# A change to a kernel

A Trainium2 kernel in raw Bass. Each change is traced through the code before it is run; then its result is given, and at the end why.

## The inputs

From the reference program:

~~~python
D_MODEL = 1024
BATCH = 1
SEQ = 512
DEPTH = 1
CHUNK = 64
Q_BLOCK = 128
SB_WIDTH = D_MODEL // 2
SB_HEAD_DIM = 64
SB_HEADS = SB_WIDTH // SB_HEAD_DIM
ML_WIDTH = D_MODEL - SB_WIDTH
ML_HEADS = 4
ML_HEAD_DIM = ML_WIDTH // ML_HEADS
MIX_WIDTH = SB_WIDTH + ML_WIDTH
CONV_WIDTH = 4
IN_SIZES = (SB_WIDTH, SB_WIDTH, SB_WIDTH, 2 * ML_WIDTH, ML_WIDTH, ML_WIDTH, ML_HEADS, ML_HEADS)
IN_WIDTH = 3 * SB_WIDTH + 4 * ML_WIDTH + 2 * ML_HEADS
PEER_HEADS = 8
PEER_NKEYS = 128
PEER_EXPERTS = PEER_NKEYS * PEER_NKEYS
PEER_TOPK = 16
PEER_QDIM = 256
PEER_HALF = PEER_QDIM // 2
PEER_TOKEN_BLOCK = 128
N_MOD = 6
EPS = 1e-6
DEPTH_2 = 2
N_META = 16
EPS_2 = 1e-5
N_A_LAYERS = DEPTH_2 // 2
N_B_LAYERS = DEPTH_2 - N_A_LAYERS
DIFF_HEAD_DIM = 64
DIFF_HEADS = D_MODEL // (2 * DIFF_HEAD_DIM)
DIFF_V_DIM = 2 * DIFF_HEAD_DIM
ROPE_THETA = 500000.0
ROT_DIM = DIFF_HEAD_DIM // 4
MLA_HEADS = D_MODEL // 64
MLA_NOPE = 64
MLA_ROPE = 32
MLA_V = 64
Q_LORA = 3 * D_MODEL // 8
CONV_W = 3
def setup_inputs(seed=0):
    out = dict(first_inputs(seed))
    for name, value in second_inputs(seed + 1).items():
        if name != "x":
            out[name + "_2"] = value
    return out
def setup_inputs(seed=0):
    import zlib
    import numpy as np
    out = dict(_drawn_inputs(seed))
    spreads = {}
    factors = {'g_norm1': 3.521,
     'b_igate': 64.0,
     'g_q_sb': 5.896,
     'g_k_sb': 5.667,
     'g_out_sb': 3.327,
     'g_out_ml': 4.29,
     'a_lambda_q1_2': 8.0,
     'a_sub_norm_2': 3.963,
     'kv_norm_2': 8.0,
     'kv_a_norm_2': 8.0,
     'b_attn_norm_2': 8.0,
     'b_q_a_norm_2': 8.0,
     'ffn_norm_2': 3.373,
     'ffn_conv_b_2': 8.0,
     'final_norm_2': 8.071}
    for name, (base, spread) in spreads.items():
        noise = np.random.default_rng([zlib.crc32(name.encode()), seed]).standard_normal(out[name].shape)
        drawn = base * np.exp(spread * noise) if base else spread * noise
        out[name] = __import__('jax').numpy.asarray(drawn.astype(out[name].dtype))
    for name, factor in factors.items():
        out[name] = (out[name] * factor).astype(out[name].dtype)
    return out
~~~

## The kernel

This version passes the check below. Parts that the changes do not touch are left out, as marked.

~~~python
from contextlib import ExitStack
import math
import numpy as np
import concourse.bass as bass
from concourse import mybir
F32 = mybir.dt.float32
F32R = mybir.dt.float32r
U32 = mybir.dt.uint32
BF16 = mybir.dt.bfloat16
ALU = mybir.AluOpType
ACT = mybir.ActivationFunctionType
AX = mybir.AxisListType.X
P = 128
D = 1024
DC = D // P
# ... lines 16 to 33 left out
KR_ROPE = 3 * QK_TILES + 3
# ... lines 35 to 37 left out
ROPE_STEPS = 2 + PER_ROPE
# ... lines 39 to 42 left out
D_FF = 2816
FC = D_FF // P
CONV2 = 3
CHUNK = 64
EPS1, EPS2 = 1e-6, 1e-5
LAM_INIT = 0.8 - 0.6 * math.exp(-0.3 * 0)
BIG = 1e30
LOWEST = -3.0e38
SLOT = 1024
RING = 4
STAGES = [("qk_sb", 2), ("v_sb", 1), ("qk_ml", 2), ("v_ml", 1),
          ("o_ml", 1),
          ("w_out", 2), ("peer_q", 4), ("experts_u", 16), ("experts", 48), ("v_diff", 2), ("qk_diff", 4), ("o_diff", 2),
          ("ffn0", 12), ("mla", 4), ("o_mla", 2), ("ffn1", 12)]
TURN = {}
_t = 0
for _n, _k in STAGES:
    TURN[_n] = _t
    _t += _k
TURNS = _t
FFN_PARTS = (6, 6, 6, 4)
FFN_FIRST = (0, 6, 12, 18)
LIVE = 12
HALVES = 2 * RING
PASS_UNITS = 12
PRODUCTS = ("A11", "A22", "S1", "A12", "S2", "S4", "S3")
SUMS = ("S3", "S1", "S2", "S4")
KEPT = ("A11", "S1", "S2", "S3")
def ffn_units():
# ... lines 72 to 78 stand in the diff
        units += [("S4", f), ("S3", f)]
        for _ in range(behind):
            units.append(("out", out))
            out += 1
    units.append(("A22", FC - 1))
    for o in range(out, DC * FC // 4):
        units.append(("out", o))
    return units
FFN_UNITS = ffn_units()
NUNITS = len(FFN_UNITS)
UNIT = {u: m for m, u in enumerate(FFN_UNITS)}
OUT_SLOTS = DC * FC // 8
TAIL_SLOT = 3 * PASS_UNITS // 2
RING_SLOTS = 2 * FC + OUT_SLOTS - TAIL_SLOT
ADDS = len(FFN_PARTS) * DC
LATER = NUNITS - RING_SLOTS
VEC = {}
VECS = [("b_ada", 6 * DC), ("g_norm1", DC), ("conv_w", DC * CONV1), ("g_q_sb", 1), ("g_k_sb", 1),
        ("g_out_sb", 4), ("g_out_ml", 4), ("g_norm2", DC), ("b_igate", 1), ("b_fgate", 1),
        ("w_gates", DC * 36), ("a_attn_norm", DC), ("lambdas", 4), ("a_sub_norm", 1), ("kv_norm", DC),
        ("kv_a_norm", KVC), ("b_attn_norm", DC), ("b_q_a_norm", QC), ("ffn_norm", 2 * DC),
        ("ffn_conv_w", 2 * FC * CONV2), ("ffn_conv_b", 2 * FC), ("final_norm", DC), ("eps", 2)]
NVEC = 0
for _n, _k in VECS:
    VEC[_n] = NVEC
    NVEC += _k
# ... lines 105 to 129 left out
class Norm:
# ... lines 131 to 135 left out
    def __init__(self, groups, tokens, bank=None, merged=None):
# ... lines 137 to 148 left out
        self.rooted = Norm.groups
# ... lines 150 to 159 left out
def build(nc, c_d, ada_d, stream, ffn_out_d, consts_d, vecs_d, tables_d, x_d, keys_d, u_rows, v_rows, chunks_d, act_d, gates_d, out_d):
    with ExitStack() as ctx:
# ... lines 162 to 209 left out
        def col(name, i=0, rows=P):
            return vec[0:rows, VEC[name] + i:VEC[name] + i + 1]
# ... lines 212 to 359 left out
        def part_of(f):
            return next(p for p in reversed(range(len(FFN_PARTS))) if f >= FFN_FIRST[p])
        def gated_at(f):
            p = part_of(f)
            return p % 2 * (LIVE // 2) + f - FFN_FIRST[p]
        def half_of(w, m):
            return w[:, m % HALVES // 2, m % 2 * BANK:(m % 2 + 1) * BANK]
        def out_block(o, i):
            p = o // PASS_UNITS
            n = 4 * (o - p * PASS_UNITS) + i
            return p, n // FFN_PARTS[p], n % FFN_PARTS[p]
        def out_unit(p, t):
            n = FFN_PARTS[p]
            return UNIT["out", p * PASS_UNITS + (t * n + n - 1) // 4]
        def outs_within(first, end):
            return [(p, t) for p in range(len(FFN_PARTS)) for t in range(DC) if first <= out_unit(p, t) < end]
# ... lines 376 to 385 left out
        def raw_half(k, m):
            kind, i = FFN_UNITS[m]
            if kind in ("S2", "S4"):
                return s_sum[k][kind == "S4"]
            if kind == "S3":
                return s_sum[k][2 + i % 2]
            if kind == "S1":
                return ring[:, (2 * i + 1) % RING, 0:BANK]
            if kind == "out":
                q = i // 2
                src = out_raw[k][out_buffer(q)] if q < TAIL_SLOT else ring[:, (2 * FC + q - TAIL_SLOT) % RING, :]
                return src[:, i % 2 * BANK:(i % 2 + 1) * BANK]
            s = (2 * i + (kind == "A22")) % RING
            return ring[:, s, BANK:] if kind in ("A12", "A22") else ring[:, s, 0:BANK]
# ... lines 400 to 407 left out
        def sb_seen(g, s):
            qs = [q for q in SB_QUERIES[g] if q >= s]
            first = SB_SLOTS[g].index((s, qs[0]))
            step = qs[1] - qs[0] if len(qs) == 2 else 1
            return first, len(qs), slice(qs[0], qs[-1] + 1, step)
# ... lines 413 to 439 left out
        slot_used = sem("slot_used")
# ... lines 441 to 449 left out
        rstd_ready = sem("rstd_ready")
# ... lines 451 to 542 left out
        silu_high = sem("silu_high")
# ... lines 544 to 548 left out
        joined = sem("joined")
# ... lines 550 to 582 left out
        s_lat = Split(n_lat)
# ... lines 584 to 598 left out
        def wait(eng, s, value):
            if not isinstance(value, int) or value > 0:
                eng.wait_ge(s, value)
        def turns(eng, n, body):
# ... lines 603 to 605 left out
            elif n > 2:
# ... lines 607 to 610 left out
        def norm_sums(pe, n, lhsT, only=None):
# ... lines 612 to 632 left out
        def norm_root(act, n, g, scale, eps):
# ... lines 634 to 637 left out
            act.activation(r if n.T == SEQ else split(r), ms_psum(n, gi), ACT.Ln,
                           bias=col("eps", eps), scale=scale).then_inc(ln_done, 1)
            act.wait_ge(ln_done, gi + 1)
            act.activation(r, r, ACT.Exp, scale=-0.5).then_inc(rstd_ready, 1)
# ... lines 642 to 646 left out
        def merged_add(dve, n, k):
            total = sq_sums[0 if n is n_diff else 1]
            dve.wait_ge(sq_ready, n.q0 + k + 1)
            if k > 1:
                dve.wait_ge(sq_added, n.a0 + k - 1)
            other = total if k > 1 else sq2[:, (n.q0 + k - 1) % 2, :]
            dve.tensor_tensor(total, sq2[:, (n.q0 + k) % 2, :], other, ALU.add).then_inc(sq_added, 1)
# ... lines 654 to 662 left out
        def scaled_low(dve, sp, c, gain, high=h_hi, low=h_lo):
            dve.wait_ge(h_hi_ready, sp.q0 + c + 1)
            dve.scalar_tensor_tensor(low[:, c, :], x[:, c, :], gain, high[:, c, :], ALU.mult, ALU.subtract)\
                .then_inc(h_split, 1)
        def norm_rstd(act, n, src, scale, eps, ready=None, behind=None):
            k = 0
            for g in range(len(n.chunks) + 1):
# ... lines 670 to 673 left out
                if g:
                    norm_root(act, n, g - 1, scale, eps)
                    if behind is not None:
                        behind(g - 1)
        def exp_log(act):
            act.preload_act_table_set("natural_log_exp_and_others")
        def norm_apply(dve, n, src, gain, dst, only=None):
            for g, group in enumerate(n.chunks):
# ... lines 682 to 684 left out
                dve.wait_ge(rstd_ready, gi + 1)
# ... lines 686 to 689 left out
        def split_normed(dve, sp, src, gain, shift=None):
# ... lines 691 to 693 left out
            dve.wait_ge(rstd_ready, gi + 1)
# ... lines 695 to 747 left out
        def span(eng, lo, hi, body):
# ... lines 749 to 753 left out
            elif hi > lo:
# ... lines 755 to 767 left out
                eng.wait_ge(slot_used, used(MLA_TURN, ROPE_SLOT + t // 2))
            else:
                eng.wait_ge(head_made, 6 + t // 2 + 1)
        def value_made(eng, i):
            if i % 5 == 4:
                eng.wait_ge(slot_used, used(MLA_TURN, V_SLOT + i // 5))
            else:
                eng.wait_ge(head_made, 8 + 4 * (i // 5) + i % 5 + 1)
        def query_made(eng, pr):
            if pr % 2:
                eng.wait_ge(slot_used, used(MLA_TURN, Q_SLOT + pr // 2))
            else:
                eng.wait_ge(head_made, 16 + pr // 2 + 1)
        def query_pair(pr):
            return (3 + pr) % 4
        def value_rows(i):
            b = i % 5
            return (0, META) if b == 0 else (META + (b - 1) * P, META + b * P)
        def unit0(k):
            return TURN[f"ffn{k}"] * RING + k * LATER
        def y_count(k, c):
            return k * 3 * (DC // 2) + 3 * (c // 2) + c % 2 + 1
        def t_count(k, j, i):
            return k * 5 * (DC // 2) + 5 * j + i + 1
        def ring_loads(k, j):
            return 16 * (TURN[f"ffn{k}"] + j // RING + 1)
# ... lines 794 to 799 stand in the diff
            kind, i = FFN_UNITS[m]
            if kind in SUMS:
                eng.wait_ge(s_added, s_count(k, kind, i))
            elif kind == "out" and i // 2 < TAIL_SLOT:
                eng.wait_ge(out_in[out_buffer(i // 2)], out_loads(k, i // 2))
            else:
                j = 2 * FC + i // 2 - TAIL_SLOT if kind == "out" else 2 * i + (kind == "A22")
                eng.wait_ge(slot_loaded[j % RING], ring_loads(k, j))
        block = ctx.enter_context(nc.Block())
        @block.sync
        def _(sp):
            for s in range(RING):
                if s == 2:
                    sp.dma_start(const[:, 0:P], consts_d[:, 0:P]).then_inc(x_in, 16)
                    sp.dma_start(vec[:, :], vecs_d).then_inc(const_in, 16)
                    sp.wait_ge(ada_in[3], 16)
                sp.dma_start(ring[:, s, :], stream[s]).then_inc(slot_loaded[s], 16)
            def load_turns(first, end):
                with sp.Fori(first, end) as i:
                    for s in range(RING):
                        sp.wait_ge(lo_ready, i * RING + (s + 1 - RING + ahead(first)))
                        sp.dma_start(ring[:, s, :], stream[bass.ds(i * RING + s, 1), :, :]
                                     .rearrange("o p n -> (o p) n")).then_inc(slot_loaded[s], 16)
            def released(j):
                if j >= 2 * FC:
                    return UNIT["out", 2 * (TAIL_SLOT + j - 2 * FC) + 1] + 1
                return UNIT[("A12", "A22")[j % 2], j // 2] + 1
            def load_ring(k, j):
                if j < RING:
                    sp.wait_ge(lo_ready, used(ffn_behind(k), j))
                else:
                    sp.wait_ge(lo_ready, unit0(k) + released(j - RING))
                    if j < 2 * FC + RING:
                        sp.wait_ge(s_added, s_count(k, "S4", (j - RING) // 2))
                sp.dma_start(ring[:, j % RING, :], stream[TURN[f"ffn{k}"] * RING + j]).then_inc(slot_loaded[j % RING], 16)
            def load_out(k, q):
                if q == 0:
                    sp.wait_ge(slot_used, used(ffn_behind(k), RING - 1))
                elif q == PASS_UNITS + 1:
                    sp.wait_ge(slot_used, unit0(k) + UNIT["out", 2 * PASS_UNITS - 1] + 1)
                else:
                    before = q - 1 if q <= PASS_UNITS else q - 2
                    sp.wait_ge(lo_ready, unit0(k) + UNIT["out", 2 * before + 1] + 1)
                sp.dma_start(out_raw[k][out_buffer(q)], ffn_out_d[k * TAIL_SLOT + q])\
                    .then_inc(out_in[out_buffer(q)], 16)
            def load_ffn(k):
                taken = 0
                load_ring(k, 0)
                for f in range(FC):
                    load_ring(k, 2 * f + 1)
                    load_ring(k, 2 * f + 2)
                    while taken < TAIL_SLOT and UNIT["out", 2 * taken] < UNIT["S3", f] + 2:
                        load_out(k, taken)
                        taken += 1
                for q in range(taken, TAIL_SLOT):
                    load_out(k, q)
                for j in range(2 * FC + 1, RING_SLOTS):
# ... lines 857 to 859 left out
            for s in range(RING):
                sp.wait_ge(lo_ready, unit0(0) + released(2 * FC + s))
# ... lines 862 to 865 left out
        def _(pe):
# ... lines 867 to 875 left out
            def tile1(name, turn, s, bank, between=None):
                split_wait(pe, name, turn, s)
                for c in range(DC):
# ... lines 879 to 881 left out
                    if between is not None:
                        between(c)
            def first_tiles(name, sp, part, between=None):
                for s in range(2):
                    split_wait(pe, name, TURN[name], s)
                for c in range(DC):
# ... lines 888 to 892 left out
                    if between is not None:
                        between(c)
# ... lines 895 to 999 left out
            for h in range(SB_HEADS):
# ... lines 1001 to 1013 left out
                elif h <= ML_HEADS:
# ... lines 1015 to 1020 left out
                elif h % 2:
# ... lines 1022 to 1037 left out
            for h in range(ML_HEADS):
# ... lines 1039 to 1044 left out
                elif h >= 2:
# ... lines 1046 to 1102 left out
            def tile_u(name, turn, s, bank, between=None):
                split_wait(pe, name, turn, s)
                for c in range(DC):
# ... lines 1106 to 1108 left out
                    if between is not None:
                        between(c)
            def early_tile(j, s, between=None):
                wait(pe, gelu_done, j * RING + (s - 1))
                tile_u("experts_u", j + TURN["experts_u"], s, 4 + s % 2, between=between)
# ... lines 1114 to 1178 left out
            for c in range(DC):
                for b in range(TB):
                    if b:
                        pe.wait_ge(y_kept, 2 * b)
                    elif T_BANKS[c] not in (4, 5):
# ... lines 1184 to 1194 left out
            def tile2(name, turn, s, pair, src=(h_hi, h_lo), spans=((0, HALF), (HALF, L)), between=None):
                split_wait(pe, name, turn, s)
                for c in range(DC):
                    if between and c == 3:
                        between()
# ... lines 1200 to 1217 left out
            def project(t):
                if t == 0:
                    pe.wait_ge(v_taken, 4)
                elif t == 1:
                    pe.wait_ge(v_taken, 10)
                elif t == 2:
# ... lines 1224 to 1226 left out
                tile2("qk_diff", TURN["qk_diff"] + t // RING, t % RING, qk_tile(t)[1],
                      between=(lambda: rotate(t - 1)) if t in (1, 2) else None)
# ... lines 1229 to 1235 left out
            def values(half):
                for s in range(RING):
# ... lines 1238 to 1255 left out
                    if half == 0 and s == 2:
                        pe.wait_ge(rstd_ready, n_diff.rooted)
# ... lines 1258 to 1346 left out
            for u in range(n + 3):
# ... lines 1348 to 1351 left out
                elif h == D_LAST and b == 1:
# ... lines 1353 to 1371 left out
            def ffn(k, n, sp):
                halves = FFN_HALVES[k]
                width = halves[0][1] - halves[0][0]
                U0, C0, F0 = unit0(k), k * len(KEPT) * FC, k * FC
# ... lines 1376 to 1387 left out
                    pe.wait_ge(h_split, sp.q0 + 2 * j + 1)
                def odd(j):
                    pe.wait_ge(h_split, sp.q0 + 2 * j + 2)
                def mixed_halves(j):
                    pe.wait_ge(t_made, t_count(k, j, 4))
                def combined(i):
                    return lambda j: (t_hi[k][j][:, i, 0:width], t_lo[k][j][:, i, 0:width])
                def out_part(m, o):
                    w = half_of(w_hi, m), half_of(w_lo, m)
                    for i in range(4):
                        p, t, j = out_block(o, i)
                        f = FFN_FIRST[p] + j
                        if t == 0:
                            pe.wait_ge(gated_split, F0 + f + 1)
                        if j == 0:
                            if p == 0 and t < 2:
                                pe.wait_ge(ln_done, n.rooted)
                                pe.wait_ge(o_added, k * DC + DC)
                            else:
                                pe.wait_ge(ffn_added, added(k, p, t) - 2)
                        g = gated_hi[k][gated_at(f)], gated_lo[k][gated_at(f)]
                        for q, (u, v) in enumerate(three(g, (w[0][:, i * P:(i + 1) * P], w[1][:, i * P:(i + 1) * P]))):
                            for b, (lo, hi) in enumerate(((META, L),) if k else halves):
                                last = pe.matmul(ps[:, 2 * (t % 2) + b, 0:hi - lo], u, v[:, lo:hi], start=j == 0 and q == 0,
                                                 stop=j == FFN_PARTS[p] - 1 and q == 2)
                    last.then_inc(slot_used, 1)
# ... lines 1414 to 1426 stand in the diff
                        product(m, bank_a(f), combined(1), mixed_halves, False, False)
                    elif kind == "S4":
                        pe.wait_ge(p_kept, C0 + 4 * f + 2)
                        product(m, BANK_C, lambda j: tokens(2 * j + 1, 1), odd, False, True)
                    elif kind == "S3":
                        pe.wait_ge(p_kept, C0 + 4 * f + 3)
                        product(m, bank_a(f), combined(0), mixed_halves, False, False)
                    elif kind == "A22":
                        pe.wait_ge(p_kept, C0 + 4 * f + 4)
                        product(m, bank_a(f), combined(2), mixed_halves, False, True)
                    else:
                        out_part(m, f)
                    if m == UNIT["S2", 0]:
                        merged_sum(pe, n)
            ffn(0, n_ffn0, s_ffn0)
            def latent_sum(c):
                if c == 5:
                    pe.wait_ge(ffn_added, ADDS)
                    merged_sum(pe, n_lat)
            def latent_slot(k):
                split_wait(pe, "mla", MLA_TURN + k // RING, k % RING)
            first_tiles("mla", s_lat, lambda s, c, pair: part2(s, c, 2 + pair), latent_sum)
            tile2("mla", MLA_TURN, 2, 0)
            pe.wait_ge(h_split, s_hq.done)
            pe.wait_ge(lat_taken, 1)
            tile2("mla", MLA_TURN, 3, 2, (hq_hi, hq_lo))
            pe.wait_ge(ln_done, n_lat.rooted)
# ... lines 1454 to 1464 left out
            for pr in range(HEAD_PAIRS):
                if pr == 0:
                    pe.wait_ge(rope_step, 3 * QK_TILES + 2)
                elif pr == 1:
                    pe.wait_ge(ln_done, n_ckv.rooted)
                elif pr == 2:
                    pe.wait_ge(lat_taken, 6)
                elif pr == 3:
                    pe.wait_ge(ln_done, n_cq.rooted)
# ... lines 1474 to 1510 left out
            for pr in range(HEAD_PAIRS):
                if pr == 0:
                    pe.wait_ge(vm_taken, 8)
                elif pr in (1, 2):
                    pe.wait_ge(rope_step, KR_ROPE + ROPE_STEPS * (pr + 1) + 2)
                elif pr == 3:
# ... lines 1517 to 1587 left out
        def _(act):
# ... lines 1589 to 1617 left out
            act.activation(i_row, ps[0:4, 4, :], ACT.Identity, bias=col("b_igate", 0, 4)).then_inc(gates_taken, 1)
# ... lines 1619 to 1624 left out
            for name, n in (("qk_sb", 8), ("v_sb", 4), ("qk_ml", 8), ("v_ml", 4), ("o_ml", 4)):
# ... lines 1626 to 1629 left out
                for t in range(n):
# ... lines 1631 to 1637 left out
                    elif name == "qk_ml" and t < TB:
# ... lines 1639 to 1815 left out
            for g in range(groups):
                step, n = g // 4, 2 * g
                if g % 4 == 0:
                    wait(act, g_saved[step % 2], 16 * (step // 2))
                if g + 1 < groups:
                    scale_hot(g + 1)
                for k in (n, n + 1):
                    if k % DC == DC - 1:
                        early_gelu(G_TURN + step // RING, step % RING)
                    act.wait_ge(g_made, k + 1)
                    act.activation(g_stage[step % 2][:, :, BATCH * (k % DC):BATCH * (k % DC + 1)],
                                   ps[:, k % 4, :].rearrange("p (t i) -> p i t", i=NKEYS), ACT.Copy).then_inc(g_kept, 1)
                if g % 4 == 3:
                    act.wait_ge(g_kept, n + 2)
                    act.dma_start(gates_d[:, step, :], g_stage[step % 2].rearrange("p i t -> p (i t)"))\
                        .then_inc(g_saved[step % 2], 16)
# ... lines 1832 to 1900 left out
            for c in range(DC):
                scaled_high(act, s_diff, c, col("a_attn_norm", c), (y_added, c + 1))
# ... lines 1903 to 1906 left out
            def v_copy(dst, half, done, taken, banks, scales=None):
                act.wait_ge(slot_used, done)
                for b in range(5):
                    r = META if b == 0 else P
                    to, src = dst[0:r, b, half * BANK:(half + 1) * BANK], ps[0:r, banks(b), :]
                    if scales is None:
                        act.activation(to, src, ACT.Copy).then_inc(taken, 1)
                    else:
                        act.activation(to, src, ACT.Identity, scale=scales[0:r, b:b + 1]).then_inc(taken, 1)
# ... lines 1916 to 1992 left out
            def out_chunks(name, k, n, sp):
                (lo1, hi1), (lo2, hi2) = FFN_HALVES[k]
                width = hi1 - lo1
                def chunk(c):
# ... lines 1997 to 2001 left out
                    act.activation(y, x[:, c, lo1:hi2], ACT.Identity, scale=col("ffn_norm", DC * k + c)).then_inc(tokens_made, 1)
                    act.wait_ge(tokens_made, y_count(k, c))
                    if c % 2 == 0:
                        act.activation(h_hi[:, c, lo1:hi1], y[:, 0:width], ACT.Copy)
                        act.wait_ge(t_made, t_count(k, j, 0))
                        act.activation(h_hi[:, c, lo2:hi2], ffn_t1[:, 0:width], ACT.Copy).then_inc(h_hi_ready, 1)
                    else:
                        act.activation(h_hi[:, c, lo1:hi2], y, ACT.Copy).then_inc(h_hi_ready, 1)
                        act.wait_ge(t_made, t_count(k, j, 3))
                        act.activation(t_hi[k][j][:, :, 0:width], ffn_w[:, :, 0:width], ACT.Copy).then_inc(tokens_made, 1)
                    merged_square(act, n, c, (o_added, k * DC + c + 1))
                for t in range(DC):
                    if t:
                        chunk(t - 1)
                    if t < RING:
                        split_next(act, name, 0, t)
                    elif t < DC - 1:
                        half_high(k, 2 * (t - RING))
                        half_high(k, 2 * (t - RING) + 1)
                chunk(DC - 1)
                half_high(k, HALVES - 2)
                half_high(k, HALVES - 1)
            out_chunks("o_diff", 0, n_ffn0, s_ffn0)
            def ffn(k, n, after):
                (lo1, hi1), (lo2, hi2) = FFN_HALVES[k]
                width, first = hi1 - lo1, META if k else 0
# ... lines 2028 to 2040 stand in the diff
                    w = VEC["ffn_conv_w"] + FC * CONV2 * k + CONV2 * f
                    act.wait_ge(a_taken, F0 + f + 1)
                    wait(act, gated_split, F0 + f - 1)
                    act.activation(u_ffn[:, f % 2, first:], a_pad[:, f % 2, first:L], ACT.Identity,
                                   bias=col("ffn_conv_b", FC * k + f), scale=vec[:, w:w + 1]).then_inc(fconv_step, 1)
                def silu(f):
                    u = u_ffn[:, f % 2, first:]
                    act.wait_ge(fconv_step, 4 * F0 + 4 * f + 3)
# ... lines 2049 to 2055 stand in the diff
                        .then_inc(silu_high, 1)
                def chunk(t):
                    ready = ffn_added, added(k, len(FFN_PARTS) - 1, t)
                    if k == 0:
                        scaled_high(act, s_lat, t, col("kv_norm", t), ready)
                    merged_square(act, after, t, ready)
                last = FC - 1
                taken = 0
                for m, (kind, f) in enumerate(FFN_UNITS):
                    act.wait_ge(slot_used, U0 + m + 1)
                    if kind in KEPT:
                        keep_product(kind, f)
                    if m == UNIT["S2", 0]:
# ... lines 2069 to 2078 stand in the diff
                        half_high(k, m + HALVES)
                    elif k == 0 and m >= NUNITS - 5 and (m - NUNITS) % 2:
# ... lines 2081 to 2087 stand in the diff
                    chunk(t)
                exp_log(act)
            ffn(0, n_ffn0, n_lat)
            act.wait_ge(ffn_added, ADDS)
            act.dma_start(table, tables_d[:, 1, :]).then_inc(tables_in, 16)
            for c in range(DC):
                scaled_high(act, s_hq, c, col("b_attn_norm", c), (ffn_added, ADDS), hq_hi)
            norm_root(act, n_lat, 0, 1.0 / D, 1)
            def next_slots(first, end):
                for k in range(first, end):
                    split_next(act, "mla", k // RING, k % RING)
            def high_latent(n, src, dst, chunks):
                act.wait_ge(normed, n.done)
                for c in range(chunks):
                    act.activation(dst[:, c, :], src[:, c, :], ACT.Copy).then_inc(h_hi_ready, 1)
            next_slots(0, 2)
            act.wait_ge(lat_taken, 2)
            norm_rstd(act, n_ckv, lambda c: ckv[:, c, :], 1.0 / KV_LORA, 1)
            next_slots(2, 4)
            high_latent(n_ckv, ckv, ckv_hi, KVC)
            next_slots(4, 5)
            act.wait_ge(lat_taken, 6)
            norm_rstd(act, n_cq, lambda c: cq[:, c, :], 1.0 / Q_LORA, 1)
            next_slots(5, 6)
            for pr in range(HEAD_PAIRS):
                if pr == 4:
# ... lines 2114 to 2139 left out
            def m_meta(step):
                if step == 0:
                    act.wait_ge(meta_step, DIFF_META_STEPS + 2)
                    act.activation(pmm[0:META, :, :], pmm[0:META, :, :], ACT.Exp, scale=scale).then_inc(meta_act, 1)
                elif step == 1:
# ... lines 2145 to 2147 left out
                elif step == 2:
# ... lines 2149 to 2230 left out
        def _(dve):
# ... lines 2232 to 2272 left out
            def qk_normed(g):
                norm_apply(dve, n_qk, lambda c: qk[:, c, :], lambda c: col("g_q_sb" if c < 4 else "g_k_sb"),
                           lambda c: qk[:, c, :], g)
            for c in range(DC):
                dve.wait_ge(win_taken, 12 + c + 1)
                wait(dve, conv_step, CONV1 * c)
                for j in range(CONV1):
                    src = conv_in[:, c, j:j + SEQ]
                    w = col("conv_w", CONV1 * c + j)
# ... lines 2282 to 2342 left out
            def y_normed(g):
                norm_apply(dve, n_ysb, lambda c: mixed[:, c, :], lambda c: col("g_out_sb", c), lambda c: mixed[:, c, :], g)
# ... lines 2345 to 2381 left out
            def ml_gated(c):
                gi = n_yml.g0 + c
                dve.wait_ge(rstd_ready, gi + 1)
                y = mixed[:, 4 + c, :]
                dve.scalar_tensor_tensor(y, y, col("g_out_ml", c), rstd1[:, gi % 2, :], ALU.mult, ALU.mult)\
# ... lines 2387 to 2430 left out
            def after(back=1):
                dve.wait_ge(route, steps[0] - (back - 1))
            grid = [P, PEER_HEADS, TOPK, TOPK]
            def finish_gates(b):
# ... lines 2435 to 2437 left out
                after()
                end(dve.reciprocal(sums[:, 1, :], sums[:, 0, :]))
                after()
# ... lines 2441 to 2444 left out
            def route_block(b):
# ... lines 2446 to 2451 left out
                after()
# ... lines 2453 to 2455 left out
                after()
# ... lines 2457 to 2459 left out
                after()
# ... lines 2461 to 2463 left out
                after()
# ... lines 2465 to 2467 left out
                after()
# ... lines 2469 to 2476 left out
                after()
# ... lines 2478 to 2480 left out
                after()
# ... lines 2482 to 2484 left out
                after()
# ... lines 2486 to 2488 left out
                after()
# ... lines 2490 to 2492 left out
                after()
# ... lines 2494 to 2496 left out
                after()
                end(dve.tensor_copy(gate_sum[b % 2][:, 0, :], top[:, :, 0]))
                after()
# ... lines 2500 to 2504 left out
                after()
# ... lines 2506 to 2510 left out
                for t in range(2):
                    after()
# ... lines 2513 to 2515 left out
                    after()
                    end(dve.tensor_tensor(onehot, onehot, halves[:, :, t, :].unsqueeze(2).broadcast_to(grid),
                                          ALU.mult))
                    after()
                    last = dve.tensor_reduce(to[:, t, :], flat, AX, ALU.add)
                    end(last)
                if b == 0:
                    after()
# ... lines 2524 to 2561 left out
            def take_rows(count):
                for _ in range(count):
# ... lines 2564 to 2577 left out
                    elif s == 0:
# ... lines 2579 to 2639 left out
            def diff_low(c):
                scaled_low(dve, s_diff, c, col("a_attn_norm", c))
# ... lines 2642 to 2645 left out
            for c in range(5, DC):
                y_add(c)
                merged_add(dve, n_diff, c - 4)
            for c in range(2, DC):
                diff_low(c)
                if c + 2 < DC:
                    merged_add(dve, n_diff, c + 2)
# ... lines 2653 to 2656 left out
            def rope(dst, raw, rotated, tmp, cos, sin, step, step0):
                dve.tensor_tensor(dst, raw, cos, ALU.mult).then_inc(step, 1)
                dve.tensor_tensor(split(tmp), rotated, split(sin), ALU.mult).then_inc(step, 1)
                rope_sum(dst, tmp, step, step0)
            def rope_sum(dst, tmp, step, step0):
                dve.wait_ge(step, step0 + 2)
                dve.tensor_tensor(dst, dst, tmp, ALU.add).then_inc(step, 1)
            dve.wait_ge(tables_in, 16)
            dve.wait_ge(rstd_ready, n_diff.rooted)
# ... lines 2666 to 2757 left out
            for c in range(8):
                gi = n_sub.g0 + c
                dve.wait_ge(rstd_ready, gi + 1)
# ... lines 2761 to 2763 left out
                dve.scalar_tensor_tensor(o_d[:, c, :], o_d[:, c, :], col("a_sub_norm"), r, ALU.mult, ALU.mult)\
# ... lines 2765 to 2768 left out
            def weight_sums(k, f):
                a, s1, (s2, s4) = ring[:, 2 * f % RING, :], raw_half(k, UNIT["S1", f]), s_sum[k][0:2]
                dve.wait_ge(slot_loaded[2 * f % RING], ring_loads(k, 2 * f))
                dve.wait_ge(slot_loaded[(2 * f + 1) % RING], ring_loads(k, 2 * f + 1))
                dve.tensor_tensor(raw_half(k, UNIT["S3", f]), a[:, 0:BANK], s1, ALU.add).then_inc(s_added, 1)
                dve.tensor_tensor(s1, s1, raw_half(k, UNIT["A22", f]), ALU.add).then_inc(s_added, 1)
                dve.wait_ge(s_added, s_count(k, "S1", f))
# ... lines 2776 to 2778 left out
            def out_add(name, k, n, sp):
# ... lines 2780 to 2801 left out
                    dve.tensor_tensor(h_lo[:, c, lo1:hi2], y[:, 1], h_hi[:, c, lo1:hi2], ALU.subtract).then_inc(h_split, 1)
                    dve.wait_ge(tokens_made, y_count(k, 2 * j + 1) + 1)
                    dve.wait_ge(t_made, t_count(k, j, 3))
                    dve.tensor_tensor(t_lo[k][j][:, :, 0:width], w, t_hi[k][j][:, :, 0:width], ALU.subtract).then_inc(t_made, 1)
                for t in range(DC):
                    dve.wait_ge(slot_used, used(TURN[name], t))
                    dve.tensor_tensor(split(x[:, t, :]), split(x[:, t, :]), pair(t % 2), ALU.add).then_inc(o_added, 1)
                    (odd_chunk if t % 2 else even_chunk)(t)
                    if t:
                        merged_add(dve, n, t)
                    if t == 3:
                        weight_sums(k, 0)
            def ffn(k, n, after):
                (lo1, hi1), (lo2, hi2) = FFN_HALVES[k]
                width, first = hi1 - lo1, META if k else 0
                U0, C0, F0 = unit0(k), k * len(KEPT) * FC, k * FC
                c1, c4, c2, c3 = (kept[k][:, i, 0:width] for i in range(4))
                def join_a(f, half):
                    dst = a_pad[:, f % 2, CONV2 - 1:]
                    if half == 0:
                        dve.wait_ge(slot_used, U0 + UNIT["A12", f] + 1)
                        dve.wait_ge(p_kept, C0 + 4 * f + 1)
                        dve.tensor_tensor(dst[:, lo1:hi1], ps[:, BANK_B, 0:width], c1, ALU.add).then_inc(joined, 1)
                    else:
                        dve.wait_ge(slot_used, U0 + UNIT["S4", f] + 1)
                        dve.wait_ge(p_kept, C0 + 4 * f + 3)
# ... lines 2828 to 2834 stand in the diff
                    for j in range(1, CONV2):
                        w = VEC["ffn_conv_w"] + FC * CONV2 * k + CONV2 * f + j
                        dve.wait_ge(fconv_step, 4 * F0 + 4 * f + j)
                        dve.scalar_tensor_tensor(u, a[:, j:j + L - first], vec[:, w:w + 1], u, ALU.mult, ALU.add)\
                            .then_inc(fconv_step, 1)
                def join_b(f):
                    dve.wait_ge(p_kept, C0 + 4 * f + 4)
                    dve.tensor_tensor(c3, c3, c4, ALU.add).then_inc(joined, 1)
                def gate(f):
                    u = u_ffn[:, f % 2, :]
# ... lines 2845 to 2851 stand in the diff
                    dve.scalar_tensor_tensor(u[:, start:hi1], ps[:, bank_a(f), start - lo1:width], -1.0, u[:, start:hi1],
                                             ALU.mult, ALU.mult).then_inc(joined, 1)
                def low_gated(f):
                    dve.wait_ge(silu_high, 2 * F0 + 2 * f + 2)
                    i = gated_at(f)
                    dve.tensor_tensor(gated_lo[k][i][:, first:], u_ffn[:, f % 2, first:], gated_hi[k][i][:, first:], ALU.subtract)\
                        .then_inc(gated_split, 1)
                def add_out(p, t):
                    dve.wait_ge(slot_used, U0 + out_unit(p, t) + 1)
# ... lines 2861 to 2872 stand in the diff
                for m, (kind, f) in enumerate(FFN_UNITS):
                    if kind == "A12":
                        join_a(f, 0)
                    elif kind == "S4":
                        join_a(f, 1)
                        norm_a(f)
# ... lines 2879 to 2889 stand in the diff
                            weight_sums(k, FFN_UNITS[m + HALVES][1] + 1)
# ... lines 2891 to 2902 stand in the diff
                dve.wait_ge(slot_used, used(MLA_TURN, k))
                dst = ckv[:, k, :] if k < 2 else kr_raw if k == 2 else cq[:, k - 3, :]
                banks = (2, 3, 0, 2, 3, 2)[k]
                dve.tensor_tensor(split(dst), pair(banks), split(r_tok), ALU.mult).then_inc(lat_taken, 1)
            def low_latent(sp, src, parts, chunks):
                for c in range(chunks):
                    low_part(dve, sp, c, src[:, c, :], 0, parts=parts)
            for c in range(DC):
                scaled_low(dve, s_hq, c, col("b_attn_norm", c), hq_hi, hq_lo)
            dve.wait_ge(rstd_ready, n_lat.rooted)
            for k in range(4):
                lat_take(k)
            norm_apply(dve, n_ckv, lambda c: ckv[:, c, :], lambda c: col("kv_a_norm", c), lambda c: ckv[:, c, :])
            low_latent(s_ckv, ckv, (ckv_hi, ckv_lo), KVC)
            lat_take(4)
            dve.wait_ge(tables_in, 32)
            dve.tensor_tensor(kr, kr_raw, tab("cos"), ALU.mult).then_inc(rope_step, 1)
            dve.wait_ge(rot_ready, QK_TILES + 1)
            dve.wait_ge(rope_step, 3 * QK_TILES + 1)
            dve.tensor_tensor(split(kr_raw), pair(0), split(tab("sin")), ALU.mult).then_inc(rope_step, 1)
            dve.wait_ge(rope_step, 3 * QK_TILES + 2)
            dve.tensor_tensor(kr, kr, kr_raw, ALU.add).then_inc(rope_step, 1)
            lat_take(5)
            norm_apply(dve, n_cq, lambda c: cq[:, c, :], lambda c: col("b_q_a_norm", c), lambda c: cq[:, c, :])
            def odd_half(dst, pr, banks):
                dve.tensor_copy(split(dst[NOPE:P, 2 * pr + 1, :]), ps[NOPE:P, 2 * banks:2 * banks + 2, 0:HALF])\
# ... lines 2929 to 2937 left out
            def query_rope(t):
                step = KR_ROPE + ROPE_STEPS * t
                raw, tmp = raw_m[:, t, :], tmp_m[:, t % 2, :]
                dve.wait_ge(rot_ready, QK_TILES + 1 + t + 1)
                if t >= 2:
                    dve.wait_ge(rope_step, step - ROPE_STEPS)
                dve.tensor_tensor(split(tmp), pair(t % 2), split(tab("sin")), ALU.mult).then_inc(rope_step, 1)
                dve.tensor_tensor(raw, raw, tab("cos"), ALU.mult).then_inc(rope_step, 1)
                dve.wait_ge(rope_step, step + 2)
# ... lines 2947 to 2994 left out
            dve.wait_ge(rstd_ready, n_fin.rooted)
            for c in range(DC):
                last = dve.scalar_tensor_tensor(y_out[:, c, :], x[:, c, :], col("final_norm", c),
# ... lines 2998 to 3011 left out
def kernel(**inp):
# ... lines 3013 to 3024 left out
    def ffn_slots(k):
        w = feature_slots(a["ffn_w_in_2"][k])
        w = w.reshape(2 * FC, P, DC // 2, 2, P).transpose(0, 1, 3, 2, 4).reshape(2, FC, P, SLOT)
        up = w.transpose(1, 0, 2, 3).reshape(2 * FC, P, SLOT)
        down = a["ffn_w_out_2"][k].reshape(FC, P, DC, P)
        blocks = [down[f, :, t] for p, n in enumerate(FFN_PARTS) for t in range(DC) for f in range(FFN_FIRST[p], FFN_FIRST[p] + n)]
# ... lines 3031 to 3058 left out
    for name, key in (("b_ada", "b_ada"), ("g_norm1", "g_norm1"), ("g_out_sb", "g_out_sb"),
                      ("g_out_ml", "g_out_ml"), ("g_norm2", "g_norm2"), ("a_attn_norm", "a_attn_norm_2"),
                      ("a_sub_norm", "a_sub_norm_2"), ("kv_norm", "kv_norm_2"), ("kv_a_norm", "kv_a_norm_2"),
# ... lines 3062 to 3065 left out
    put("ffn_conv_w", a["ffn_conv_w_2"].reshape(2, CONV2, FC, P).transpose(3, 0, 2, 1).reshape(P, 2 * FC * CONV2))
# ... lines 3067 to 3138 left out
~~~

## The check

Each version is built for the chip and then run in the instruction-level simulator with its race detector on. The run must end, and the outputs must be finite and agree with the reference within bounds. A version can fail by a data race, a semaphore race, a deadlock, NaN or inf, wrong values, a read of memory that it has not written, or a refusal by the build. The simulator fills memory that was never written with NaN and refuses most reads of bytes that still belong to an earlier tile.

## Change 1, to the kernel above

~~~diff
--- before.py
+++ after.py
@@ -72,7 +72,7 @@
     units, out = [], 0
     for f in range(FC):
         units += [("A11", f)] + ([("A22", f - 1)] if f else []) + [("S1", f), ("A12", f), ("S2", f)]
-        between, behind = (0, 0) if f < 6 else (1, 1) if f < 18 else (2, 1) if f < FC - 1 else (0, 1)
+        between, behind = (0, 0) if f < 6 else (0, 2) if f in FFN_FIRST else (1, 1) if f < 18 else (2, 1) if f < FC - 1 else (1, 1)
         for _ in range(between):
             units.append(("out", out))
             out += 1
@@ -794,6 +794,9 @@
         def out_loads(k, q):
             first = (15, 3)[out_buffer(q)] * k
             return 16 * (first + (q + 1 if q < PASS_UNITS else 13 + (q - PASS_UNITS) // 2 if q % 2 == 0 else (q - 13) // 2 + 1))
+        def join_count(k, step, f):
+            n = {"a1": -1 if f else 1, "a2": 2, "b": 3, "g2": 5 if f < FC - 1 else 4, "g1": 6 if f < FC - 1 else 5}[step]
+            return k * 5 * FC + 5 * f + n
         def s_count(k, kind, f):
             return k * len(SUMS) * FC + len(SUMS) * f + SUMS.index(kind) + 1
         def raw_loaded(eng, k, m):
@@ -1414,13 +1417,13 @@
                 for m, (kind, f) in enumerate(FFN_UNITS):
                     pe.wait_ge(lo_ready, U0 + m + 1)
                     if kind == "A11":
-                        wait(pe, joined, 5 * F0 + 5 * f - 5)
+                        wait(pe, joined, join_count(k, "g1", f - 2) if f > 1 else 0)
                         product(m, bank_a(f), lambda j: tokens(2 * j, 0), even, True, False)
                     elif kind == "S1":
-                        wait(pe, joined, 5 * F0 + 5 * f - 3)
+                        wait(pe, joined, join_count(k, "a2", f - 1) if f else 0)
                         product(m, BANK_C, lambda j: tokens(2 * j, 1), even, True, False)
                     elif kind == "A12":
-                        wait(pe, joined, 5 * F0 + 5 * f - 4)
+                        wait(pe, joined, join_count(k, "a1", f - 1) if f else 0)
                         product(m, BANK_B, lambda j: tokens(2 * j + 1, 0), odd, True, True)
                     elif kind == "S2":
                         pe.wait_ge(p_kept, C0 + 4 * f + 1)
@@ -2028,13 +2031,13 @@
                 U0, F0 = unit0(k), k * FC
                 def keep_product(kind, f):
                     if kind == "A11":
-                        wait(act, joined, 5 * F0 + 5 * f - 4)
+                        wait(act, joined, join_count(k, "a1", f - 1) if f else 0)
                     elif kind == "S1":
-                        wait(act, joined, 5 * F0 + 5 * f - 2)
+                        wait(act, joined, join_count(k, "b", f - 1) if f else 0)
                     elif kind == "S2":
-                        wait(act, joined, 5 * F0 + 5 * f - 3)
+                        wait(act, joined, join_count(k, "a2", f - 1) if f else 0)
                     else:
-                        wait(act, joined, 5 * F0 + 5 * f - 1)
+                        wait(act, joined, join_count(k, "g2", f - 1) if f else 0)
                     bank = BANK_C if kind == "S1" else bank_a(f)
                     act.activation(kept[k][:, KEPT.index(kind), 0:width], ps[:, bank, 0:width], ACT.Copy).then_inc(p_kept, 1)
                 def first_tap(f):
@@ -2049,7 +2052,7 @@
                     act.activation(u, u, ACT.Silu).then_inc(silu_high, 1)
                 def high_gated(f):
                     p = part_of(f)
-                    act.wait_ge(joined, 5 * F0 + 5 * f + 5)
+                    act.wait_ge(joined, join_count(k, "g1", f))
                     if p >= 2:
                         act.wait_ge(slot_used, U0 + UNIT["out", (p - 1) * PASS_UNITS - 1] + 1)
                     act.activation(gated_hi[k][gated_at(f)][:, first:], u_ffn[:, f % 2, first:], ACT.Copy)\
@@ -2069,10 +2072,12 @@
                         norm_root(act, n, 0, 1.0 / D, 1)
                     if kind == "S3":
                         first_tap(f)
-                    elif kind == "A22":
-                        silu(f)
-                    elif kind == "A12" and f:
+                    elif kind == "S1" and f:
+                        silu(f - 1)
+                    elif kind == "S4" and f:
                         high_gated(f - 1)
+                    elif m == UNIT["A22", last]:
+                        silu(last)
                     elif m == UNIT["A22", last] + 1:
                         high_gated(last)
                     if m + HALVES < NUNITS:
@@ -2081,7 +2086,7 @@
                         split_slot(act, MLA_TURN, (m + 5 - NUNITS) // 2)
                         if m == NUNITS - 1:
                             split_slot(act, MLA_TURN, RING - 1)
-                    while taken < DC - 2 and m > UNIT["A22", last] and out_unit(3, taken + 1) <= m:
+                    while taken < DC - 2 and m > UNIT["A22", last] and out_unit(3, taken) <= m:
                         chunk(taken)
                         taken += 1
                 for t in range(taken, DC):
@@ -2828,7 +2833,9 @@
                         dve.tensor_tensor(dst[:, lo2:hi2], ps[:, BANK_C, 0:width], c2, ALU.add).then_inc(joined, 1)
                 def norm_a(f):
                     a = a_pad[:, f % 2, CONV2 - 1 + lo1:CONV2 - 1 + hi2]
-                    dve.wait_ge(joined, 5 * F0 + 5 * f + 2)
+                    dve.wait_ge(joined, join_count(k, "a2", f))
+                    if f == 0:
+                        dve.wait_ge(rstd_ready, n.rooted)
                     dve.tensor_tensor(a, a, r_tok[:, lo1:hi2], ALU.mult).then_inc(a_taken, 1)
                 def taps(f):
                     u, a = u_ffn[:, f % 2, first:], a_pad[:, f % 2, first:]
@@ -2845,7 +2852,7 @@
                     dve.wait_ge(silu_high, 2 * F0 + 2 * f + 1)
                     dve.tensor_tensor(u[:, first:], u[:, first:], r_tok[:, first:], ALU.mult).then_inc(fconv_step, 1)
                     dve.wait_ge(fconv_step, 4 * F0 + 4 * f + 4)
-                    dve.wait_ge(joined, 5 * F0 + 5 * f + 3)
+                    dve.wait_ge(joined, join_count(k, "b", f))
                     dve.scalar_tensor_tensor(u[:, lo2:hi2], c3, -1.0, u[:, lo2:hi2], ALU.mult, ALU.mult).then_inc(joined, 1)
                     dve.wait_ge(slot_used, U0 + UNIT["A22", f] + 1)
                     start = max(first, lo1)
@@ -2861,12 +2868,16 @@
                     wait(dve, ffn_added, added(k, p, t) - DC if p else 0)
                     to = out_tokens(k, x[:, t, :])
                     dve.tensor_tensor(to, to, out_banks(k, p, t), ALU.add).then_inc(ffn_added, 1)
+                def last_chunk(t):
+                    if k == 0:
+                        scaled_low(dve, s_lat, t, col("kv_norm", t))
+                    if t:
+                        merged_add(dve, after, t)
                 def half_low(m):
                     dve.wait_ge(hi_ready, U0 + m + 1)
                     dve.tensor_tensor(half_of(w_lo, m), raw_half(k, m), half_of(w_hi, m), ALU.subtract).then_inc(lo_ready, 1)
                 dve.wait_ge(lo_ready, U0 + HALVES)
                 weight_sums(k, 1)
-                dve.wait_ge(rstd_ready, n.rooted)
                 if k == 0:
                     dve.memset(a_pad[:, :, 0:CONV2 - 1], 0.0).then_inc(pads_zeroed, 1)
                     dve.wait_ge(pads_zeroed, PADS + 1)
@@ -2879,11 +2890,8 @@
                     elif kind == "out":
                         for p, t in outs_within(m, m + 1):
                             add_out(p, t)
-                            if p == len(FFN_PARTS) - 1:
-                                if k == 0:
-                                    scaled_low(dve, s_lat, t, col("kv_norm", t))
-                                if t:
-                                    merged_add(dve, after, t)
+                            if p == len(FFN_PARTS) - 1 and t:
+                                last_chunk(t - 1)
                     if m + HALVES < NUNITS:
                         half_low(m + HALVES)
                         if FFN_UNITS[m + HALVES][0] == "S3" and FFN_UNITS[m + HALVES][1] + 1 < FC:
@@ -2891,12 +2899,15 @@
                     if kind == "S3":
                         taps(f)
                         join_b(f)
-                    elif kind == "A22":
-                        gate(f)
                     elif kind == "A12" and f:
+                        gate(f - 1)
+                    elif kind == "S4" and f:
                         low_gated(f - 1)
+                    elif m == UNIT["A22", FC - 1]:
+                        gate(FC - 1)
                     elif m == UNIT["A22", FC - 1] + 1:
                         low_gated(FC - 1)
+                last_chunk(DC - 1)
             out_add("o_diff", 0, n_ffn0, s_ffn0)
             ffn(0, n_ffn0, n_lat)
             def lat_take(k):
~~~

### Trace

1. The diff, in order.
- `ffn_units`: `between, behind` becomes (0, 2) at f = 6, 12, 18 and (1, 1) at f = 21.
- New `join_count`; every `joined` wait on PE, ACT and DVE is rewritten with it (banks `bank_a`, `BANK_B`, `BANK_C`; buffers `kept`, `u_ffn`).
- ACT: `silu(f - 1)` moves to S1, `high_gated(f - 1)` to S4, `silu(last)` to A22 of 21. `chunk` starts one output tile sooner.
- DVE: the `rstd_ready` wait moves into `norm_a(0)`; `gate(f - 1)` moves to A12, `low_gated(f - 1)` to S4, `gate(21)` to A22 of 21. `last_chunk(t - 1)` trails `add_out(3, t)` by one tile.

2. Unit count. Old: 12·2 + 3·3 + 1 = 34 outs before the last A22. New: f = 6..17 gives 24, f = 18 gives 2, f = 19 and 20 give 6, f = 21 gives 2, so 34 again. NUNITS stays 154 + 44 = 198, and `RING_SLOTS`, `LATER` and the `% HALVES` positions hold.

3. Are gated tiles ready for their outs? `out_block` puts t = 0 of part 0 in out 0 (f 0..3) and out 1 (f 4, 5). PE waits `gated_split >= F0 + f + 1`. `low_gated(5)` now runs on DVE at S4 of 6; outs 0 and 1 both follow S3 of 6. The same holds at f = 12 (outs 12, 13 need 11) and f = 18 (outs 24, 25 need 17). Out 36 needs f = 21: `low_gated(21)` runs at A22 + 1, which is out 34. The (0, 2) setting is what avoids a PE wait on a later unit.

4. Does `join_count` match the DVE order? Increments: a1(0)=1, a2(0)=2, b(0)=3; at f = 1 A12 does `join_a(1,0)`=4, then `gate(0)` gives 5 and 6; a2(1)=7, b(1)=8; then a1(2)=9, g2(1)=10, g1(1)=11. The formula gives a1(1)=5-1=4, g2(0)=5, g1(0)=6, a2(1)=7, b(1)=8. Middle f = 10: a1=49, g2(9)=50, g1(9)=51, a2=52, b=53. Last: a1(21)=104, g2(20)=105, g1(20)=106, a2=107, b=108, g2=105+4=109, g1=110. For k = 1 the base is 110. All agree, and DVE alone increments it in the printed lines.

5. Does each rewritten wait cover the right reader? `kept` order is A11, S1, S2, S3, unpacked as c1, c4, c2, c3. c1 is last read by a1, c4 by `join_b`, c2 by a2, c3 by g2; the ACT waits name exactly a1, b, a2, g2 of f - 1. On PE, BANK_C's last reader is a2(f-1), BANK_B's is a1(f-1), and `bank_a(f)`'s is g1(f-2). The old A11 value 5f - 5 meant g1(f-2), so the bank alternates with f. `gate(f-1)` now reads `bank_a(f-1)` while PE is in f, and A11 f+1 waits for g1(f-1). The Trainium skill's PSUM page reports an error for two engines on one bank and quadrant; these waits keep them apart. For k = 1, f < 2 the wait vanishes, but all of DVE's joins and gates of the first FFN lie behind `pe.wait_ge(ffn_added, ADDS)` in `latent_sum`.

6. Could ACT, DVE and PE block one another in one f?
- ACT at S1 f needs b(f-1) and taps(f-1), both from DVE at S3 f-1.
- DVE at A12 f needs slot_used A12 f, p_kept for A11 f and `silu(f-1)`, all earlier; the half_low there needs ACT's half at the same unit, which waits for nothing later.
- ACT keeping S3 f needs g2(f-1), from A12 f.
- ACT at S4 f needs g1(f-1), from A12 f; for f - 1 = 12 it also needs out 11, which ends f = 11; for 18, out 23, which ends f = 17.
No edge points forward.

7. Counters of `silu_high` and `fconv_step`. ACT order is silu(0), high(0), silu(1): counts 1, 2, 3, and at the end high(20) at S4 of 21 precedes silu(21) at A22. `fconv_step`: gate(f-1)'s increment 4(f-1)+4 is awaited before DVE reaches `norm_a(f)`, and `first_tap(f)` waits `a_taken >= F0+f+1`. So its increment cannot overtake. `u_ffn[f % 2]` is released by `gated_split >= F0 + f - 1`, low_gated(f-2).

8. Sync queue. At f = 6, `UNIT["out",0]` = S3 + 1 < S3 + 2, so slot 0 is still issued there; out 12, 24 and 28 behave alike. Load 6 waits lo_ready of out 11, written by DVE at A11 of 11. Ring 27 follows it and waits A22 of 11, split at out 11 - 6; `weight_sums(13)` needs it at S3 of 12 minus 8, which is out 11 - 1. Late: load 14 waits out 25 (split at A11 of 18), and ring 41 is needed at A11 of 19. Load 15 waits out 27, split at out 24; ring 43 is needed at A11 of 20. Ring 44, needed for out 36 at S2 of 21, waits A12 of 20. Everything is produced before it is needed.

9. Does the moved `rstd_ready` wait expose anything? Readers of `r_tok` are `norm_a` and `gate`; `norm_a(0)` comes first and now waits. The removed position also preceded the memset of `a_pad` and `join_a(0, 0)`. Before them DVE has waited for every o_diff tile (`slot_used, used(TURN[name], t)`), for ACT's last token copy and for `lo_ready >= U0 + HALVES`, which follows ACT's halves 6 and 7. The placement of `a_pad` is left out; the printed waits leave no PE or ACT work of the previous phase open. `join_a(0,0)` itself waits for A12 and p_kept.

10. Tail. ACT at out 36+t runs `chunk(t)` for t < 6, waiting for `add_out(3, t)`, which DVE does first in that unit. DVE at out 37 then runs `last_chunk(0)`, needing chunk(0). Could square buffers close a cycle? Any wait in chunk(2) for the sum at 1 is met by `last_chunk(1)` at out 38, which needs only chunk(1). At out 43 DVE waits for chunk(6), after ACT's loop; the last split_slot precedes it, and the earlier schedule already had DVE waiting at out 42 for a chunk after that loop. `merged_add` runs for 1..7 in order, closing with `last_chunk(7)`. h_hi and h_lo are overwritten only after slot_used passes A22 of 21, behind all token reads by PE.

11. Weighing. No count, bank or ordering failure was found. The riskiest new access is the delayed `gate(f-1)` read of `ps[:, bank_a(f-1)]` during PE's work on f; `join_count(k, "g1", f - 2)` before A11 closes it. The remaining doubt is the unprinted placement of `a_pad`. The forecast is that the version passes.

Verdict before the run: it passes the check (chance of passing: 86 in 100).

### Result

The version passed the check. It also gave the right result on a Trainium2 chip.

## Why change 1 passed

A near version failed with a data race:

~~~text
RaceCondition: Single-core race (core 0)
READ(arena_64) without proper synchronization with prior op WRITE(arena_64) which is DVE instruction #2115, but this READ is only synchronized with DVE instructions through #2114.
Prior Instruction I-27615 : DVE TensorScalarPtr wait:S[slot_used]>=348 out=[dt.float32@arena_64_set+1060:[[25776, 128], [1, 264]]] in=[dt.float32@ps_set+2048:[[4096, 128], [1, 264]], -1, dt.float32@arena_64_set+1060:[[25776, 128], [1, 264]]] op0=AluOpType.mult reverse0=False op1=AluOpType.mult reverse1=False apply_transpose=False is_tensor_scalar_addr=False is_scalar_tensor_tensor=True is_tensor_tensor_scan=False negate_second_output=False  update:S[joined]++1
[cut]
~~~

From that version to this one (the hunks that bear on the fault; 4 others are left out):

~~~diff
--- before.py
+++ after.py
@@ -795,4 +795,7 @@
             first = (15, 3)[out_buffer(q)] * k
             return 16 * (first + (q + 1 if q < PASS_UNITS else 13 + (q - PASS_UNITS) // 2 if q % 2 == 0 else (q - 13) // 2 + 1))
+        def join_count(k, step, f):
+            n = {"a1": -1 if f else 1, "a2": 2, "b": 3, "g2": 5 if f < FC - 1 else 4, "g1": 6 if f < FC - 1 else 5}[step]
+            return k * 5 * FC + 5 * f + n
         def s_count(k, kind, f):
             return k * len(SUMS) * FC + len(SUMS) * f + SUMS.index(kind) + 1
@@ -2050,5 +2053,5 @@
                 def high_gated(f):
                     p = part_of(f)
-                    act.wait_ge(joined, 5 * F0 + 5 * f + 5)
+                    act.wait_ge(joined, join_count(k, "g1", f))
                     if p >= 2:
                         act.wait_ge(slot_used, U0 + UNIT["out", (p - 1) * PASS_UNITS - 1] + 1)
~~~

The riskiest point is ACT's copy of `u_ffn` in `high_gated(f)`, which must follow both DVE halves of `gate(f)`. The move puts `gate(f - 1)` at A12 of f, after `join_a(f, 0)`, so one more `joined` increment precedes the gate's two. For f = 0 the order is a1(0)=1, a2(0)=2, b(0)=3, a1(1)=4, g2(0)=5, g1(0)=6. The line that holds is `act.wait_ge(joined, join_count(k, "g1", f))`, which gives 6.

The near version had the new order with `5 * F0 + 5 * f + 5`, which is 5 and is met by g2. Its message fits. `TURN["ffn0"]` is 85, so `unit0(0)` is 340; `UNIT["A22", 0]` is 7, so `slot_used>=348` marks g1(0), DVE #2115, reading `ps` at +2048 and updating `joined`. The read was ordered only through #2114, which the count makes g2(0). The message does not name the reader; likely it is the ACT copy in `high_gated(0)`.

The earlier kernel ran `gate(f)` before A12 of f + 1, so 5f + 5 was g1 there. Code and message decide this: a wait on the shared semaphore must reach at least the count of the increment on the last write that it is to cover. The near version on a chip: not run.

The trace in hindsight. The forecast was right. Step 4 decided it: its counts 4, 5, 6 for a1(1), g2(0), g1(0) are the ones on which the near version's old value 5 fell short. Steps 5 and 7 close the readers of the banks, `kept` and `u_ffn`. Step 3's last sentence is too wide: at f = 6 and f = 12 the old (1, 1) puts only out 0 or out 12 before S4, and these need f 0..3 and f 6..9, which are ready by then. The new setting avoids a forward wait at f = 18, where the old (2, 1) puts out 25, which needs f = 17, before S4. Recounted and agreeing: 34 outs before the last A22, NUNITS 198, the end values 108, 109, 110, and the load positions of step 8. Step 9 rested on the unprinted placement of `a_pad`, and the square-buffer question in step 10 on left-out lines; the pass shows neither raised a fault in the check, and the chip gave the right result.

To carry over. When an instruction that increments a shared semaphore moves past another that increments the same one, recount every wait on that semaphore in the new order, and check that a wait for a two-part write reaches the second part's count.
